# A change to a kernel

A Trainium2 kernel in Tile. Each change is traced through the code before it is run; then its result is given, and at the end why.

## The inputs

From the reference program:

~~~python
D_MODEL = 1024
BATCH = 1
SEQ = 256
DEPTH = 2
N_A = DEPTH // 2
N_B = DEPTH - N_A
PLE_DIM = 256
FOX_HEADS = 16
FOX_HEAD_DIM = D_MODEL // FOX_HEADS
FOX_IN = 3 * D_MODEL + FOX_HEADS
FOX_GATE_BIAS = 3.0
MLA_HEADS = 16
QK_NOPE_DIM = 128
QK_ROPE_DIM = 64
V_HEAD_DIM = 128
Q_LORA_RANK = 384
KV_LORA_RANK = 256
ROPE_THETA = 10000.0
D_FF = 2816
BLOCK_Q = 128
LN_EPS = 1e-5
RMS_EPS = 1e-6
ALPHA = (2 * DEPTH) ** 0.25
BETA = (8 * DEPTH) ** -0.25
kernel_name = 'yoco_fox_mla_macaron_deepnorm'
_drawn_inputs = setup_inputs
def setup_inputs(seed: int = 0) -> dict:
    key = jax.random.key(seed)
    ks = iter(jax.random.split(key, 32))
    f32 = jnp.float32
    def nrm(shape, fan_in, scale=1.0):
        return jax.random.normal(next(ks), shape, f32) * (scale * fan_in ** -0.5)
    def gain(shape):
        return 1.0 + 0.02 * jax.random.normal(next(ks), shape, f32)
    def small(shape, s=0.02):
        return s * jax.random.normal(next(ks), shape, f32)
    x = jax.random.normal(next(ks), (BATCH, SEQ, D_MODEL), f32)
    p = jax.random.normal(next(ks), (DEPTH, BATCH, SEQ, PLE_DIM), f32)
    ffn1_w_in = nrm((DEPTH, D_MODEL, 2 * D_FF), D_MODEL)
    ffn1_w_out = nrm((DEPTH, D_FF, D_MODEL), D_FF, BETA)
    ffn2_w_in = nrm((DEPTH, D_MODEL, 2 * D_FF), D_MODEL)
    ffn2_w_out = nrm((DEPTH, D_FF, D_MODEL), D_FF, BETA)
    ln_g = gain((DEPTH, 4, D_MODEL))
    ln_b = small((DEPTH, 4, D_MODEL))
    ple_w_gate = nrm((DEPTH, D_MODEL, D_MODEL), D_MODEL)
    ple_b_gate = small((DEPTH, D_MODEL))
    ple_w_proj = nrm((DEPTH, PLE_DIM, D_MODEL), PLE_DIM, BETA)
    fox_w_in = nrm((N_A, D_MODEL, FOX_IN), D_MODEL)
    fox_w_in = fox_w_in.at[:, :, 2 * D_MODEL:3 * D_MODEL].multiply(BETA)
    fox_b_f = FOX_GATE_BIAS + 0.5 * jax.random.normal(next(ks), (N_A, FOX_HEADS), f32)
    fox_w_o = nrm((N_A, D_MODEL, D_MODEL), D_MODEL, BETA)
    mla_w_dq = nrm((N_B, D_MODEL, Q_LORA_RANK), D_MODEL)
    mla_q_norm = gain((N_B, Q_LORA_RANK))
    mla_w_uq = nrm((N_B, Q_LORA_RANK, MLA_HEADS, QK_NOPE_DIM + QK_ROPE_DIM), Q_LORA_RANK)
    mla_w_o = nrm((N_B, MLA_HEADS * V_HEAD_DIM, D_MODEL), MLA_HEADS * V_HEAD_DIM, BETA)
    kv_w_down = nrm((D_MODEL, KV_LORA_RANK + QK_ROPE_DIM), D_MODEL)
    kv_norm = gain((KV_LORA_RANK,))
    kv_w_up = nrm((KV_LORA_RANK, MLA_HEADS, QK_NOPE_DIM + V_HEAD_DIM), KV_LORA_RANK)
    kv_w_up = kv_w_up.at[:, :, QK_NOPE_DIM:].multiply(BETA)
    return {'x': x, 'p': p,
            'ffn1_w_in': ffn1_w_in, 'ffn1_w_out': ffn1_w_out,
            'ffn2_w_in': ffn2_w_in, 'ffn2_w_out': ffn2_w_out,
            'ln_g': ln_g, 'ln_b': ln_b,
            'ple_w_gate': ple_w_gate, 'ple_b_gate': ple_b_gate, 'ple_w_proj': ple_w_proj,
            'fox_w_in': fox_w_in, 'fox_b_f': fox_b_f, 'fox_w_o': fox_w_o,
            'mla_w_dq': mla_w_dq, 'mla_q_norm': mla_q_norm, 'mla_w_uq': mla_w_uq, 'mla_w_o': mla_w_o,
            'kv_w_down': kv_w_down, 'kv_norm': kv_norm, 'kv_w_up': kv_w_up}
def setup_inputs(seed=0):
    import zlib
    import numpy as np
    out = dict(_drawn_inputs(seed))
    spreads = {}
    factors = {'ple_b_gate': 8.0, 'fox_b_f': 38.368, 'mla_q_norm': 8.0, 'kv_norm': 8.0}
    for name, (base, spread) in spreads.items():
        noise = np.random.default_rng([zlib.crc32(name.encode()), seed]).standard_normal(out[name].shape)
        drawn = base * np.exp(spread * noise) if base else spread * noise
        out[name] = __import__('jax').numpy.asarray(drawn.astype(out[name].dtype))
    for name, factor in factors.items():
        out[name] = (out[name] * factor).astype(out[name].dtype)
    return out
~~~

## The kernel

This version passes the check below. Parts that the changes do not touch are left out, as marked.

~~~python
import math
from collections import deque
from contextlib import ExitStack
import concourse.bass as bass
import concourse.tile as tile
from concourse import mybir
from concourse.masks import make_identity
from concourse._compat import with_exitstack
F32 = mybir.dt.float32
F32R = mybir.dt.float32r
AF = mybir.ActivationFunctionType
ALU = mybir.AluOpType
D = 1024
DFF = 2816
NCH = DFF // 256
PLE = 256
QR = 384
ALPHA = math.sqrt(2.0)
LN_EPS = 1e-5
RMS_EPS = 1e-6
NEG = -1e30
NSLOT = 10
NRAW = 3
DMA_NS = 4200.0
# ... lines 25 to 31 stand in the diff
SW_H01 = 2
SW_KD = 0
SWEEPS = (
    (((0, 0), (0, 1), (1, 0)),),
    (((0, 0), (1, 0)), ((0, 1),)),
# ... lines 37 to 40 left out
ENDS = ((0, 512), (512, 768), (768, 1024))
GROUPS = ((2, 3, 4), (5, 6, 7), (8, 9, 10))
VRING = ((0, 0), (1, 1), (1, 2), (2, 2))
ORDER = (
    "hold 1", "f 2", "dq 0 0", "dq 0 1", "dq 0 2", "dq 0 3", "dq 0 4", "dq 0 5", "f 2", "dq 0 6", "V 0 1",
    "dq 0 7", "dq 0 8", "dq 0 9", "dq 0 10", "f 1", "dq 0 11", "rms 0", "f 1", "V 0 0", "XT 1 0", "vlo 0 0",
    "vlo 0 1", "V 1 0", "dqs 0", "l", "f 1", "XT 1 1", "f 3", "dq 1 0", "dq 1 1", "dq 1 2", "dq 1 3", "cqT 0",
    "dq 1 4", "f 3", "dq 1 5", "dq 1 6", "dq 1 7", "dq 1 8", "dq 1 9", "dq 1 10", "dq 1 11", "qr 0 0", "rms 1",
    "dqs 1", "rope 0 0", "vlo 1 0", "V 1 1", "l", "cqT 1", "qr 0 1", "qr 1 0", "f 3", "rope 1 0", "exp", "zT 0",
    "gen 0", "gen 1", "zT 1", "f 3", "qr 1 1", "QK 0", "sm 0", "f 1", "l", "QK 1", "sm 1", "f 3", "div 1 0",
    "f 3", "div 0 0", "rc 0", "rot 0 0 0", "rot 0 1 0", "rot 0 2 0", "f 2", "vlo 1 1", "V 2 0", "f 2", "gen 2",
    "T 0", "gen 3", "f 1", "AV 0", "vlo 2 0", "rc 1", "rot 1 0 0", "rot 1 1 0", "rot 1 2 0", "a", "T 1", "f 4",
    "zs 0 0", "f 3", "f 4", "QK 2", "f 2", "zs 1 0", "y", "sm 2", "a", "f 3", "div 2 0", "O 0 1", "f 1", "AV 1",
    "f 4", "QK 3", "gen 4", "f 1", "O 0 0", "T 2", "sm 3", "a", "div 3 0", "l", "O 1 0", "O 1 1", "AV 2", "f 4",
    "a", "f 3", "gen 5", "T 3", "f 4", "l", "QK 4", "sm 4", "f 1", "f 1", "div 4 0", "f 1", "f 3", "f 1", "f 4",
    "O 2 1", "O 2 0", "AV 3", "f 2", "zU 0 0", "gen 6", "T 4", "a", "QK 5", "sm 5", "f 2", "div 5 0", "f 2",
    "l", "f 3", "O 3 0", "f 1", "V 2 1", "vlo 2 1", "f 4", "AV 4", "f 4", "O 3 1", "l", "gen 7", "T 5", "a",
    "QK 6", "sm 6", "f 2", "O 4 1", "div 6 0", "l", "f 1", "O 4 0", "f 4", "zU 1 0", "AV 5", "f 4", "T 6", "a",
    "QK 7", "sm 7", "f 4", "gen 8", "div 7 0", "l", "zU 0 1", "f 4", "gen 9", "f 4", "QK 8", "a", "AV 6", "T 7",
    "f 2", "O 5 0", "sm 8", "f 1", "O 5 1", "div 8 0", "f 3", "O 6 0", "f 4", "f 1", "V 3 0", "vlo 3 0", "f 3",
    "l", "AV 7", "gen 10", "f 1", "T 8", "a", "QK 9", "f 1", "f 1", "a", "O 7 0", "f 1", "sm 9", "l", "div 9 0",
    "AV 8", "zU 1 1", "f 1", "f 4", "gen 11", "f 2", "T 9", "a", "QK 10", "f 4", "sm 10", "l", "f 2", "O 8 0",
    "V 3 1", "div 10 0", "vlo 3 1", "AV 9", "f 4", "gen 12", "T 10", "a", "QK 11", "sm 11", "f 3", "div 11 0",
    "l", "f 1", "O 9 0", "AV 10", "f 4", "gen 13", "a", "QK 12", "T 11", "sm 12", "f 4", "a", "div 12 0", "f 2",
    "l", "O 10 0", "AV 11", "a", "gen 14", "T 12", "QK 13", "f 3", "sm 13", "l", "f 3", "div 13 0", "l",
    "O 11 0", "f 4", "f 2", "f 4", "a", "QK 14", "gen 15", "AV 12", "T 13", "sm 14", "f 1", "div 14 0", "l",
    "O 12 0", "AV 13", "O 6 1", "f 3", "QK 15", "f 3", "T 14", "f 4", "lend", "O 13 0", "sm 15", "f 1", "f 1",
    "div 15 0", "l", "AV 14", "O 7 1", "hold 0", "O 8 1", "hold 1", "f 3", "gb", "f 1", "T 15", "O 9 1",
# ... lines 69 to 71 left out
class Dummy:
    def __getattr__(self, _):
        return self
    def __call__(self, *a, **k):
        return self
    def __getitem__(self, _):
        return self
class Recorder:
    def __init__(self):
        self.seq = []
    def use(self, key):
        self.seq.append(key)
# ... lines 84 to 90 stand in the diff
        self.nc, self.raw_pool, self.pool, self.loads = nc, raw_pool, pool, loads
        seen = []
        self.groups = []
        for key in seq:
            g = group_of(key)
# ... lines 96 to 100 left out
        for key in seq:
            if key not in self.left:
                self.left[key] = 0
                members[group_of(key)].append(key)
            self.left[key] += 1
        self.order = [k for g in self.groups for k in members[g]]
        self.index = {k: i for i, k in enumerate(self.order)}
        self.last_of = {members[g][-1]: i for i, g in enumerate(self.groups)}
        self.raw, self.hl = {}, {}
        self.slots = [f"hl{i}" for i in range(NSLOT)]
        self.slot_of = {}
        self.kept = set()
        self.loaded = self.ready = 0
# ... lines 114 to 117 left out
        self.between = {}
        self.hold = False
        self.rest = None
        self.at = 0
    def load(self, n=NRAW):
        while self.loaded < len(self.groups) and self.loaded < self.done + n:
            g = self.groups[self.loaded]
            r = self.raw_pool.tile([128, 2048], F32, name="raw")
            self.loads(self.nc.sync, g, r, (1, 1, 2, 4)[min(self.loaded, 3)], self.between)
            self.raw[g] = r
            self.dma_t = max(self.dma_t, self.pe_t, self.dve_t) + DMA_NS * WIDTH.get(g[0], 2048) / 2048
            self.arrives[g] = self.dma_t + 2000
            self.loaded += 1
    def ahead(self):
        if self.ready == len(self.order) or not self.slots or self.rest is not None:
            return
        if self.arrives.get(group_of(self.order[self.ready]), 1e12) <= self.pe_t + 500:
            self.split(half=True)
    def fill(self, n):
        while self.ready < min(self.at + n, len(self.order)) and self.slots and group_of(self.order[self.ready]) in self.raw:
            self.split()
    def split_now(self):
        self.ahead()
        self.later()
    def later(self):
# ... lines 143 to 149 stand in the diff
        src, parts, n = unit_of(key, self.raw[group_of(key)])
        slot = self.slots.pop(0)
        self.slot_of[key] = slot
        w = self.pool.tile([128, 2, 1024], F32R, tag=slot, name=slot, bufs=1)
        hi, lo = w[:parts, 0, :n], w[:parts, 1, :n]
        shape = src.shape
        if len(shape) == 3:
            hi = hi.rearrange("p (a b) -> p a b", b=shape[2])
            lo = lo.rearrange("p (a b) -> p a b", b=shape[2])
        elif len(shape) == 4:
            hi = hi.rearrange("p (a b c) -> p a b c", b=shape[2], c=shape[3])
# ... lines 161 to 178 stand in the diff
            def rest():
                nc.vector.tensor_tensor(lo, src, hi.bitcast(F32), op=ALU.subtract)
                self.busy(dve=n)
                self.split_done(key, w)
# ... lines 183 to 189 stand in the diff
        self.hl[key] = w
        self.ready += 1
        if key in self.last_of:
            self.done = self.last_of[key] + 1
            self.load()
    def lend(self, *tags):
        self.retire()
        for t in tags:
            self.kept.discard(t)
            self.slots.append(t)
    def reclaim(self, *tags):
        for t in tags:
            if t in self.slots:
                self.slots.remove(t)
            self.kept.add(t)
    def retire(self):
        if self.pending is not None and self.left[self.pending] == 0:
            t = self.slot_of.pop(self.pending)
            if t not in self.kept:
                self.slots.append(t)
        self.pending = None
    def check(self, tag):
        self.retire()
        assert tag in self.kept and tag not in self.slot_of.values(), tag
    def busy(self, act=0, dve=0, pe=0):
# ... lines 215 to 220 left out
    def pair(self, n):
        self.busy(act=n)
        self.dve_t = max(self.dve_t, self.act_t + 100)
        self.busy(dve=n)
    def pump(self):
        if self.ready == len(self.order) or not self.slots or self.hold:
            return
        arrival = self.arrives.get(group_of(self.order[self.ready]), 1e12)
        if arrival <= self.pe_t + 500 and max(self.act_t, self.dve_t) <= self.pe_t + SLACK_NS:
            self.split()
    def use(self, key):
        self.retire()
        self.load()
        i = self.index[key]
        self.at = max(self.at, i + 1)
        while self.ready <= i:
            assert self.slots, (key, self.slot_of)
            self.split()
            self.pe_t = max(self.pe_t, self.dve_t)
        self.pump()
        self.left[key] -= 1
        self.pending = key
        return self.hl[key]
WIDTH = {"fvc": 1632, "kd": 1280, "dq": 1536, "kq": 1280, "kvv": 1024, "ff": 1024, "pb": 64}
def group_of(key):
    k = key[0]
    if k in ("win", "fv", "kd", "dq"):
        return key[:-1] + (key[-1] // 2,)
    if k in ("wout", "fvb", "fvc", "fk", "fq", "fo", "pg", "pp", "mo", "qr"):
        return key[:-1] + (key[-1] // 2,)
    if k in ("kvk", "qn"):
        return ("kq", key[-1])
    return key
def unit_of(key, raw):
    k, u = key[0], key[-1] % 2
    if k in ("win", "fv"):
        return raw.rearrange("p (k c) -> p k c", c=512)[:, 2 * u : 2 * u + 2, :], 128, 1024
    if k == "fvc":
        n = 816 if key[-1] < 2 else 544
        return raw[:, n * u : n * u + n], 128, n
    if k in ("wout", "fvb", "fo", "pg", "pp", "mo", "qr"):
        return raw[:, 1024 * u : 1024 * u + 1024], 128, 1024
    if k in ("fk", "fq"):
        return raw.rearrange("p (k c) -> p k c", c=256)[:, :, 128 * u : 128 * u + 128], 128, 1024
    if k == "pb":
        return raw[0:1, 0:1024], 1, 1024
    if k == "kd":
        return raw[:, 640 * u : 640 * u + 640], 128, 640
    if k == "dq":
        return raw[:, 768 * u : 768 * u + 768], 128, 768
    if k == "qn":
        return raw[:, 512:1280], 128, 768
    if k == "kvv":
        return raw[:, 0:1024], 128, 1024
    if k == "kvk":
# ... lines 276 to 353 stand in the diff
def cols(ap):
    if isinstance(ap, Dummy):
        return 0
    return math.prod(ap.shape[1:])
def pbcast(row, n):
    return bass.AP(tensor=row.tensor, offset=row.offset, ap=[[0, 128], [1, n]])
class Trunk:
    def __init__(self, nc, pools, a, S, rec):
        self.nc, self.a, self.S = nc, a, S
        self.sb, self.ps = pools
        self.rec = rec
        self.bg = deque()
        self.setup()
    def tl(self, shape, dt, tag, bufs):
        return self.sb.tile(shape, dt, tag=tag, name=tag, bufs=bufs)
    def own(self, shape, dt, tag):
        self.S.check(tag)
        return self.tl(shape, dt, tag, 1)
    def bank(self, tag):
        bufs = {"y": 4, "h": 2, "tr": 2}[tag]
        return self.ps.tile([128, 512], F32, tag=tag, name=tag, bufs=bufs)
    def dma(self, out, in_):
        if not self.rec:
            self.nc.sync.dma_start(out, in_)
    def use(self, key):
        w = self.S.use(key)
        if self.bg:
            self.bg.popleft()()
        return w
# ... lines 383 to 385 left out
    def setup(self):
        nc = self.nc
        one = lambda shape, dt, name: self.tl(shape, dt, name, 1)
        self.x = [one([128, D], F32, f"x{t}") for t in range(2)]
        self.ident = one([128, 128], F32, "ident")
        self.mask = one([128, 384], F32, "mask")
        self.mhalf = one([128, 1], F32, "mhalf")
        self.ones = one([128, 128], F32R, "ones")
# ... lines 394 to 405 stand in the diff
        nc.gpsimd.memset(self.mhalf, -0.5)
        nc.scalar.activation(warm, self.mhalf, AF.Silu)
        if not self.rec:
            make_identity(nc, self.ident)
        for c0 in (0, 256):
            nc.gpsimd.affine_select(
                out=self.mask[:, c0 : c0 + 128], in_=self.mask[:, c0 : c0 + 128],
# ... lines 413 to 419 stand in the diff
            self.nc.tensor.matmul(hot[:, 0:384], self.mask[:, 0:128], self.mask, start=True, stop=True)
# ... lines 421 to 429 stand in the diff
        mm(out, lhsT(0), rhs(1), False, False)
        mm(out, lhsT(1), rhs(0), False, stop)
        self.S.pump()
    def mm(self, out, lhsT, rhs, start, stop):
        self.nc.tensor.matmul(out, lhsT, rhs, start=start, stop=stop)
        self.S.busy(pe=cols(out))
    def transpose(self, out, in_):
        self.nc.tensor.transpose(out, in_, self.ident)
        self.S.busy(pe=256)
    def parts(self, hi, lo, src):
        self.nc.scalar.activation(hi, src, AF.Copy)
        self.nc.vector.tensor_tensor(lo, src, hi.bitcast(F32), op=ALU.subtract)
        self.S.pair(cols(src))
    def transposed(self, t, src, halves=(0, 1), ring="tr"):
        for h in halves:
            tr = self.bank(ring)
            for i in range(4):
                k = 4 * h + i
                self.transpose(
                    tr[:, 128 * i : 128 * i + 128], src[:, 128 * k : 128 * k + 128])
            self.parts(
                self.xT[:, t, 0, 4 * h : 4 * h + 4, :], self.xT[:, t, 1, 4 * h : 4 * h + 4, :],
                tr.rearrange("p (k c) -> p k c", c=128),
            )
    def XT(self, t, halves=(0, 1)):
        self.transposed(t, self.x[t], halves)
    def moving(self, ps, t, name, width, at=None, what=None, sweeps=0):
        order = [(u, terms) for terms in SWEEPS[sweeps] for u in range(4)]
        count = 0
        for n, (u, ps_) in enumerate(order):
            if at is not None and count >= at:
                what()
                at = None
            count += 2 * len(ps_)
            w = self.use(name + (u,))
            for kk in range(2):
                k = 2 * u + kk
                for i, j in ps_:
                    self.mm(
                        ps, self.xT[:, t, i, k, :], w[:, j, width * kk : width * kk + width],
# ... lines 470 to 472 left out
    def load_gb(self, li, i):
        self.gb = self.tl([128, 2, D], F32, "gb", 1)
        if not self.rec:
            self.dma(self.gb[:, 0, :], pbcast(self.a["ln_g"][li, i], D))
            self.dma(self.gb[:, 1, :], pbcast(self.a["ln_b"][li, i], D))
    def ln_stats(self, st, t, c0, w, y, alpha):
        nc = self.nc
        xs = self.x[t][:, c0 : c0 + w]
        nc.vector.scalar_tensor_tensor(xs, xs, alpha, y, op0=ALU.mult, op1=ALU.add)
        nc.vector.bn_stats(st, xs)
        self.S.busy(dve=2 * w)
    def ln_apply(self, t, st, eps, last=False):
# ... lines 485 to 491 left out
        self.S.busy(dve=1200 + 4 * 512)
        if last:
            todo = [(0, 0, 512), (0, 512, 1024)] + [(1, c0, c1) for c0, c1 in ENDS]
        else:
            todo = [(i, 512 * n, 512 * n + 512) for n in range(2) for i in range(2)]
        for i, c0, c1 in todo:
            xs = self.x[t][:, c0:c1]
            nc.vector.scalar_tensor_tensor(
                xs, xs, rs if i else mv[:, 0:1], self.gb[:, i, c0:c1],
                op0=ALU.mult if i else ALU.subtract, op1=ALU.add if i else ALU.mult,
# ... lines 502 to 507 left out
    def ffn(self, li, which, lni, kv=False, ple=False, at=None, cold=False):
        nc, S = self.nc, self.S
        at = at or {}
        y = [[self.bank("y") for n in range(2)] for t in range(2)]
        g, gT = {}, {}
        def H(c, t, at=None, what=None, sweeps=0):
            ps = self.bank("h")
            self.moving(ps, t, ("win", li, which, c), 512, at, what, sweeps)
# ... lines 516 to 565 stand in the diff
            gt = g[c][:, 256 * t : 256 * t + 256]
            nc.scalar.activation(gt, ps[:, 0:256], AF.Silu)
            nc.vector.tensor_tensor(gt, gt, ps[:, 256:512], op=ALU.mult)
            self.S.busy(act=256, dve=256)
        def T(c, ring):
            tr = self.bank(ring)
            for t in range(2):
                for kt in range(2):
                    self.transpose(
                        tr[:, 256 * kt + 128 * t : 256 * kt + 128 * t + 128],
                        g[c][:, 256 * t + 128 * kt : 256 * t + 128 * kt + 128],
                    )
            o = self.tl([128, 2, 512], F32R, "g4", 5)
            self.parts(o[:, 0, :], o[:, 1, :], tr)
            gT[c] = o
        def HT(c, what=None):
# ... lines 582 to 588 stand in the diff
                    k = 2 * u + kk
                    o = ps[b // 2][:, 256 * (b % 2) : 256 * (b % 2) + 256]
                    col = slice(512 * kk + 128 * b, 512 * kk + 128 * b + 128)
                    self.mm3(
# ... lines 593 to 598 stand in the diff
            self.S.busy(act=512, dve=512)
            o = self.tl([128, 2, 512], F32R, "g4", 5)
            self.parts(o[:, 0, :], o[:, 1, :], gt)
            gT[c] = o
        def W(c, ts, what=None):
            for kt in range(2):
                w = self.use(("wout", li, which, 2 * c + kt))
                for t in ts:
                    for n in range(2):
                        if kt == 1 and what:
                            what(n)
                        self.mm3(
# ... lines 611 to 613 left out
                            c == 0 and kt == 0, c == NCH - 1 and kt == 1,
                        )
        both = (0, 1)
        if kv:
            self.kv_down(0)
        if cold:
            first()
        else:
            H(0, 0, sweeps=SW_H00)
            H(1, 0, HAT, lambda: self.XT(1), SW_H10)
            if kv:
                self.kv_down(1)
            H(0, 1, sweeps=SW_H01)
            H(1, 1)
        n = NCH
        def spare(ring):
            tr = self.bank(ring)
# ... lines 631 to 639 stand in the diff
        for i, group in enumerate((((1,) + GROUPS[0]) if cold else GROUPS[0],) + GROUPS[1:]):
            for c in group:
                for f in at.get(c, ()):
                    f()
                if c == 4:
                    self.load_gb(li, lni)
                HT(c, turns[i] if c == group[0] else None)
            if i == 1 and kv:
                self.flush()
                self.kv_transpose_rope()
            if i == 2 and ple:
                self.ple_project(li)
            while late and (late[0] <= group[-1]) and not (i == 0 and late[0] == 1 and not cold):
                W(late.pop(0), both)
        for c in range(n - STAG, n):
            W(c, (0,))
        self.ln(0, y[0], 2 * ALPHA, 4 * LN_EPS)
        for c in range(n - STAG, n):
            W(c, (1,), (lambda h: self.XT(0, (h,))) if c == n - 1 else None)
# ... lines 659 to 678 stand in the diff
        self.pj = self.own([128, 4, 512], F32, "ota")
        for t in range(2):
            for n in range(2):
                ps = self.bank(("h", "tr")[n])
                for k in range(2):
                    w = self.use(("pp", li, k))
# ... lines 685 to 688 left out
                nc.scalar.activation(self.pj[:, 2 * t + n, :], ps, AF.Copy)
    def ple(self, li, last):
        nc, S = self.nc, self.S
        y, st = {}, {}
        def bias(t, blocks):
            w = self.use(("pb", li))
            for c0, c1 in blocks:
                y[t, c0] = self.bank("y")
                self.mm(y[t, c0][:, 0 : c1 - c0], self.ones, w[:, 0, c0:c1], True, False)
        def gate(t, k, blocks):
            w = self.use(("pg", li, k))
            for c0, c1 in blocks:
                self.mm3(
                    y[t, c0][:, 0 : c1 - c0], lambda i: self.xT[:, t, i, k, :],
                    lambda i: w[:, i, c0:c1], False, k == 7,
                )
        def post(t, c0, c1):
# ... lines 706 to 712 left out
            self.S.busy(act=c1 - c0, dve=c1 - c0)
# ... lines 714 to 720 left out
        for c0, c1 in full:
# ... lines 722 to 744 left out
        for c0, c1 in blocks:
# ... lines 746 to 749 left out
    def fox(self, li):
        nc, S, a = self.nc, self.S, self.a
# ... lines 752 to 758 left out
        def VB(t, what=None):
# ... lines 760 to 772 left out
        def VC(t, at={}):
# ... lines 774 to 787 left out
        def ws(key, out, at={}, hold=False):
# ... lines 789 to 800 left out
        fs = self.own([128, 2048], F32, "fs")
# ... lines 802 to 857 left out
        def gates_transpose():
            tr = self.bank("tr")
# ... lines 860 to 872 left out
        qk = self.own([128, 2, 2, 512], F32R, "qk")
        OT = [self.own([128, 4, 2, 256], F32R, tag) for tag in ("ota", "otb")]
        def gen(j, key, c0, at={}, hold=False):
# ... lines 876 to 883 left out
        def QK(j, ring):
            sb = [self.bank(ring) for _ in range(2)]
            half = [slice(0, 64), slice(64, 128)]
# ... lines 887 to 901 left out
        def softmax(j):
# ... lines 903 to 906 left out
            pair = self.tl([128, 768], F32, "P", 2)
            P = [pair[:, 384 * s : 384 * s + 384] for s in range(2)]
# ... lines 909 to 939 left out
        def T(j):
            P = st.pop(j)
            o = self.tl([128, 2, 768], F32R, "PT", 1)
            b0, b1 = self.bank("tr"), self.bank("tr")
            for s in range(2):
                for q in range(2):
                    nc.tensor.transpose(
                        b0[:, 256 * s + 128 * q : 256 * s + 128 * q + 128],
                        P[s][:, 128 * q : 128 * q + 128], self.ident,
                    )
            self.parts(o[:, 0, 0:512], o[:, 1, 0:512], b0)
            for s in range(2):
                self.transpose(b1[:, 128 * s : 128 * s + 128], P[s][:, 256:384])
            self.parts(o[:, 0, 512:768], o[:, 1, 512:768], b1[:, 0:256])
            PT[j] = o
# ... lines 955 to 1017 left out
        S.hold = False
# ... lines 1019 to 1044 left out
        nc.scalar.activation(junk, src, AF.Square, accum_out=ss)
# ... lines 1046 to 1049 left out
        nc, S = self.nc, self.S
        ps = self.bank("h")
# ... lines 1052 to 1084 left out
    def kv_transpose(self):
# ... lines 1086 to 1091 left out
    def mla(self, li):
        nc, S, a = self.nc, self.S, self.a
# ... lines 1094 to 1101 left out
        qk = self.own([128, 2, 2, 512], F32R, "qk")
        dqb, dqr = {}, {}
        def dq(t, n):
# ... lines 1105 to 1190 left out
        def zT_first(t, ring="tr"):
            tr = self.bank(ring)
# ... lines 1193 to 1209 left out
        def zT_last(t, q, ring="tr"):
            tr = self.bank(ring)
# ... lines 1212 to 1249 left out
        def softmax(h):
# ... lines 1251 to 1253 left out
            P = self.tl([128, 768], F32, "P", 2)[:, 0:384]
# ... lines 1255 to 1280 left out
        def T(h):
            P = st.pop(h)
            b = self.bank("tr")
            for i in range(3):
                self.transpose(b[:, 128 * i : 128 * i + 128], P[:, 128 * i : 128 * i + 128])
            o = self.tl([128, 2, 384], F32R, "PT", 1)
            self.parts(o[:, 0, :], o[:, 1, :], b[:, 0:384])
            PT[h] = o
# ... lines 1289 to 1293 left out
        def AV(h):
# ... lines 1295 to 1299 left out
            for m, (i, jj) in enumerate(((0, 0), (0, 1), (1, 0))):
                self.mm(
                    ps[:, 0:256], v[0, g][:, i, c : c + 128], o[:, jj, 0:256], m == 0, False
                )
            for m, (i, jj) in enumerate(((0, 0), (0, 1), (1, 0))):
                self.mm(
# ... lines 1306 to 1308 left out
            self.parts(ot[:, 0, :], ot[:, 1, :], ps[:, 0:256])
        y = [[None] * 2 for _ in range(2)]
        def O(h, t):
            w = self.use(("mo", h))
# ... lines 1313 to 1317 left out
        def room():
            for t in range(2):
                for n in range(2):
                    y[t][n] = self.bank("y")
        def hold(x):
            S.hold = bool(x)
        steps = dict(
            dq=dq, rms=rms, dqs=dq_scale, cqT=cq_transpose, V=V, vlo=vlo, qr=q_rope, rope=rope, rc=rope_copy, rot=rotate, zT=zT_first,
            zs=z_split, zU=zT_last, gen=gen, QK=QK, sm=softmax, div=divide, T=T, AV=AV, O=O, y=room, hold=hold,
            f=S.fill, a=S.ahead, l=S.later, XT=lambda t, n: self.XT(t, (n,)),
            exp=lambda: self.ready_for(AF.Exp), gb=lambda: self.load_gb(li, 1),
            lend=lambda: S.lend("qk"), ln=lambda t: self.ln(t, y[t], ALPHA, LN_EPS),
        )
        for step in ORDER:
            f, *x = step.split()
            steps[f](*map(int, x))
        S.lend("ota", "otb", "fs")
    def run(self):
        S = self.S
        keep = lambda *t: (lambda: S.reclaim(*t))
        ple = lambda li: {
# ... lines 1339 to 1345 stand in the diff
        self.kv_setup()
        self.ple(0, False)
        S.reclaim("fs")
        self.ffn(1, "ffn1", 0, kv=True, at={8: [keep("qk", "ota", "otb")]})
        self.mla(1)
        self.ffn(1, "ffn2", 2, ple=True, at=ple(1))
        self.load_gb(1, 3)
        self.ple(1, True)
@with_exitstack
def tile_trunk(ctx: ExitStack, tc: tile.TileContext, a):
    nc = tc.nc
    sb = ctx.enter_context(tc.tile_pool(name="sb", bufs=1))
    raw = ctx.enter_context(tc.tile_pool(name="raw", bufs=NRAW))
    ps = ctx.enter_context(tc.tile_pool(name="ps", bufs=1, space=bass.MemoryType.PSUM))
# ... lines 1360 to 1376 stand in the diff
    cos, sin = np.cos(ang).astype(np.float32), np.sin(ang).astype(np.float32)
    return np.ascontiguousarray(
        np.stack([np.concatenate([cos, cos], 1), np.concatenate([-sin, sin], 1)], 1)
    )
def kernel(**inputs):
    import numpy as _np
    import concourse.bacc as _bacc
    import concourse.tile as _tile
    from concourse import mybir as _mybir
# ... lines 1386 to 1392 stand in the diff
        aps[name] = nc.dram_tensor(
            f"in_{name}_dram", v.shape, _mybir.dt.from_np(v.dtype), kind="ExternalInput"
        ).ap()
    aps["out"] = nc.dram_tensor("out_0_dram", (1, 256, 1024), _mybir.dt.float32, kind="ExternalOutput").ap()
    with _tile.TileContext(nc) as tc:
# ... lines 1398 to 1400 left out
~~~

## The check

Each version is built for the chip and then run in the instruction-level simulator with its race detector on. The run must end, and the outputs must be finite and agree with the reference within bounds. A version can fail by a data race, a semaphore race, a deadlock, NaN or inf, wrong values, a read of memory that it has not written, or a refusal by the build. The simulator fills memory that was never written with NaN and refuses most reads of bytes that still belong to an earlier tile. Tile gives a tile its slot at its first write; tiles of one tag take their slots in the order in which the code first writes them, while other ready work may be reordered; a deadlock over slots is found when the kernel is built.

## Change 1, to the kernel above

~~~diff
--- before.py
+++ after.py
@@ -25,7 +25,6 @@
 SLACK_NS = 1600.0
 STAG = 3
 HAT = 12
-FINE = 4
 QUIET = {("fk", 0): 0, ("fq", 0): 0, ("fk", 1): 3, ("fq", 1): 0}
 SW_H00 = 0
 SW_H10 = 1
@@ -84,7 +83,7 @@
         return Dummy()
     def pump(self, *a, **k):
         pass
-    lend = reclaim = check = load = busy = pair = split = ahead = later = split_now = fill = pump
+    lend = reclaim = check = load = busy = pair = split = split_pieces = ahead = later = split_now = fill = pump
     between, hl, hold = {}, {}, False
 class Stream:
     def __init__(self, nc, raw_pool, pool, loads, seq):
@@ -143,7 +142,7 @@
         if self.rest is not None:
             f, self.rest = self.rest, None
             f()
-    def split(self, between=lambda: None, half=False):
+    def split(self, half=False):
         self.later()
         nc = self.nc
         key = self.order[self.ready]
@@ -161,18 +160,13 @@
             lo = lo.rearrange("p (a b c) -> p a b c", b=shape[2], c=shape[3])
         t = self.arrives[group_of(key)]
         self.act_t, self.dve_t = max(self.act_t, t), max(self.dve_t, t)
-        def part(c):
-            nc.scalar.activation(hi[:, c], src[:, c], AF.Copy)
-            nc.vector.tensor_tensor(lo[:, c], src[:, c], hi[:, c].bitcast(F32), op=ALU.subtract)
-        if self.ready < FINE:
-            self.hl[key] = w
-            part(slice(0, 1))
-            between()
-            part(slice(1, 2))
-        elif key[0] == "pb":
+        def both():
+            nc.scalar.activation(hi, src, AF.Copy)
+            nc.vector.tensor_tensor(lo, src, hi.bitcast(F32), op=ALU.subtract)
+        if key[0] == "pb":
             nc.gpsimd.memset(w[:, 0, :].bitcast(F32), 0.0)
             lo = w[32:33, 0, :n]
-            part(slice(None))
+            both()
         elif half:
             nc.scalar.activation(hi, src, AF.Copy)
             self.busy(act=n)
@@ -183,7 +177,24 @@
             self.rest = rest
             return
         else:
-            part(slice(None))
+            both()
+        self.pair(n)
+        self.split_done(key, w)
+    def split_pieces(self, key, todo):
+        nc = self.nc
+        assert key == self.order[self.ready]
+        src, _, n = unit_of(key, self.raw[group_of(key)])
+        slot = self.slots.pop(0)
+        self.slot_of[key] = slot
+        w = self.pool.tile([128, 2, 1024], F32R, tag=slot, name=slot, bufs=1)
+        hi, lo = (w[:, i, :].rearrange("p (a b) -> p a b", b=512) for i in range(2))
+        for x in todo:
+            if callable(x):
+                x()
+                continue
+            k, c = x[0], slice(*x[1:])
+            nc.scalar.activation(hi[:, k, c], src[:, k, c], AF.Copy)
+            nc.vector.tensor_tensor(lo[:, k, c], src[:, k, c], hi[:, k, c].bitcast(F32), op=ALU.subtract)
         self.pair(n)
         self.split_done(key, w)
     def split_done(self, key, w):
@@ -276,78 +287,30 @@
         return raw[:, 0:512], 128, 512
     raise KeyError(key)
 def make_loads(a):
-    def rows(ap, k0, n):
-        return ap[k0 * 128 : (k0 + n) * 128, :].rearrange("(k p) c -> p k c", p=128)
     def loads(q, g, raw, fine, between):
         k, i = g[0], g[-1]
         if k == "win":
-            w = a[g[2]][0][g[1]]
-            c = g[3]
-            r = raw.rearrange("p (k c) -> p k c", c=512)
-            n = fine
-            for k0 in range(0, 4, n):
-                if n == 1 and (i, k0) in between:
-                    between[i, k0]()
-                for s in range(2):
-                    c0 = DFF * s + 256 * c
-                    q.dma_start(
-                        r[:, k0 : k0 + n, 256 * s : 256 * s + 256], rows(w[:, c0 : c0 + 256], 4 * i + k0, n)
-                    )
-        elif k == "fv":
-            w = a["fox_w_in"][0]
-            q.dma_start(raw.rearrange("p (k c) -> p k c", c=512), rows(w[:, 2048:2560], 4 * i, 4))
+            w = a[g[2]][0][g[1], g[3], i]
+            for k0 in range(0, 4, fine):
+                between.pop((i, k0), lambda: None)()
+                c = slice(512 * k0, 512 * (k0 + fine))
+                q.dma_start(raw[:, c], w[:, c])
+        elif k == "wout":
+            q.dma_start(raw, a[g[2]][1][g[1], i])
+        elif k in ("fv", "fo", "mo", "fk", "fq"):
+            q.dma_start(raw, a[k][i])
         elif k == "fvb":
-            w = a["fox_w_in"][0]
-            q.dma_start(raw.rearrange("p (k c) -> p k c", c=256), rows(w[:, 2560:2816], 0, 8))
-        elif k == "fvc":
-            w = a["fox_w_in"][0]
-            n = 6 - 4 * i
-            q.dma_start(raw[:, 0 : 272 * n].rearrange("p (k c) -> p k c", c=272), rows(w[:, 2816:3088], 6 * i, n))
-        elif k in ("fk", "fq"):
-            w = a["fox_w_in"][0]
-            c = (1024 if k == "fk" else 0) + 256 * i
-            q.dma_start(raw.rearrange("p (k c) -> p k c", c=256), rows(w[:, c : c + 256], 0, 8))
-        elif k in ("wout", "fo", "pg", "pp", "mo"):
-            if k == "wout":
-                w = a[g[2]][1][g[1]]
-            elif k == "fo":
-                w = a["fox_w_o"][0]
-            elif k == "mo":
-                w = a["mla_w_o"][0]
-            elif k == "pg":
-                w = a["ple_w_gate"][g[1]]
-            else:
-                w = a["ple_w_proj"][g[1]]
-            q.dma_start(raw.rearrange("p (k c) -> p k c", c=1024), rows(w, 2 * i, 2))
+            q.dma_start(raw, a[k])
+        elif k in ("fvc", "qr"):
+            w = a[f"{k}{i}"]
+            q.dma_start(raw[:, 0 : w.shape[1]], w)
+        elif k in ("pg", "pp"):
+            q.dma_start(raw, a[k][g[1], i])
         elif k == "pb":
             q.dma_start(raw[0:1, 0:1024], a["ple_b_gate"][g[1] : g[1] + 1, :])
-        elif k == "kd":
-            q.dma_start(raw[:, 0:1280].rearrange("p (k c) -> p k c", c=320), rows(a["kv_w_down"], 4 * i, 4))
-        elif k == "dq":
-            q.dma_start(raw[:, 0:1536].rearrange("p (k c) -> p k c", c=384), rows(a["mla_w_dq"][0], 4 * i, 4))
-        elif k == "qr":
-            w = a["mla_w_uq"][0]
-            for s in range(2):
-                kk = 2 * i + s
-                if kk < 3:
-                    q.dma_start(
-                        raw[:, 1024 * s : 1024 * s + 1024].rearrange("p (h d) -> p h d", d=64),
-                        w[128 * kk : 128 * kk + 128, :, 128:192],
-                    )
-        elif k == "kvv":
-            w = a["kv_w_up"]
-            for kk in range(2):
-                q.dma_start(
-                    raw[:, 512 * kk : 512 * kk + 512].rearrange("p (h d) -> p h d", d=128),
-                    w[128 * kk : 128 * kk + 128, 4 * i : 4 * i + 4, 128:256],
-                )
-        elif k == "kq":
-            for kk in range(5):
-                w, r = (a["kv_w_up"], kk) if kk < 2 else (a["mla_w_uq"][0], kk - 2)
-                q.dma_start(
-                    raw[:, 256 * kk : 256 * kk + 256].rearrange("p (h d) -> p h d", d=128),
-                    w[128 * r : 128 * r + 128, 2 * i : 2 * i + 2, 0:128],
-                )
+        elif k in ("kd", "dq", "kvv", "kq"):
+            w = a[k][i]
+            q.dma_start(raw[:, 0 : w.shape[1]], w)
         else:
             raise KeyError(g)
     return loads
@@ -394,12 +357,10 @@
         self.xT = one([128, 2, 2, 8, 128], F32R, "xT")
         self.rope = one([128, 2, 2, 64], F32, "rope")
         nc.gpsimd.memset(self.mask, 0.0)
-        self.load_x(0, 0)
-        x = lambda t, q: lambda: self.load_x(t, q)
-        self.S.between = {
-            (0, 1): x(1, 0), (0, 2): x(0, 1), (0, 3): x(1, 1),
-            (1, 0): x(0, 2), (1, 1): x(1, 2), (1, 2): x(0, 3), (1, 3): x(1, 3),
-        }
+        self.xraw = self.tl([128, 8, 256], F32, "fs", 1)
+        self.load_xt(0, 1, nc.scalar)
+        x = lambda *k: lambda: self.load_xt(*k, nc.sync)
+        self.S.between = {(0, 1): x(1, 2), (0, 2): x(2, 4), (1, 0): x(4, 8)}
         self.S.load(2)
         self.spin(2)
         warm = self.tl([128, 1], F32, "ss", 2)
@@ -413,7 +374,7 @@
                 pattern=[[-1, 128]], compare_op=ALU.is_ge, fill=NEG, base=0, channel_multiplier=1,
             )
         nc.gpsimd.memset(self.ones.bitcast(F32), 1.0)
-        self.S.lend("ota", "otb", "qk", "fs")
+        self.S.lend("ota", "otb", "qk")
     def spin(self, n):
         hot = self.bank("y")
         for _ in range(n):
@@ -421,9 +382,12 @@
     def ready_for(self, func):
         warm = self.tl([128, 1], F32, "ss", 2)
         self.nc.scalar.activation(warm, self.mhalf, func)
-    def load_x(self, t, q):
-        c = slice(256 * q, 256 * q + 256)
-        self.dma(self.x[t][:, c], None if self.rec else self.a["x"][0, 128 * t : 128 * t + 128, c])
+    def load_xt(self, k0, k1, q):
+        if not self.rec:
+            q.dma_start(self.xraw[:, k0:k1, :], self.a["xt"][:, k0:k1, :])
+    def load_x(self):
+        for t in range(2):
+            self.dma(self.x[t], None if self.rec else self.a["x"][0, 128 * t : 128 * t + 128, :])
     def mm3(self, out, lhsT, rhs, start, stop):
         mm = self.mm
         mm(out, lhsT(0), rhs(0), start, False)
@@ -516,50 +480,34 @@
             act(c, t, ps)
         def first():
             ps = [self.bank("h") for _ in range(2)]
-            def part(t, k, w):
-                for i, j in SWEEPS[4][0]:
-                    self.mm(
-                        ps[t], self.xT[:, t, i, k, :], w[:, j, 512 * (k % 2) : 512 * (k % 2) + 512],
-                        k == 0 and (i, j) == (0, 0), k == 7 and (i, j) == SWEEPS[4][0][-1],
+            key = lambda u: ("win", li, which, 0, u)
+            def xs(k):
+                def f():
+                    self.parts(
+                        self.xT[:, :, 0, k, :], self.xT[:, :, 1, k, :],
+                        self.xraw[:, k, :].rearrange("p (t c) -> p t c", c=128),
                     )
-            def turn(t, q):
-                tr = self.bank("tr")
-                c = slice(2 * q, 2 * q + 2)
-                for i in range(2):
-                    k = 2 * q + i
-                    self.transpose(tr[:, 128 * i : 128 * i + 128], self.x[t][:, 128 * k : 128 * k + 128])
-                self.parts(
-                    self.xT[:, t, 0, c, :], self.xT[:, t, 1, c, :],
-                    tr[:, 0:256].rearrange("p (k c) -> p k c", c=128),
-                )
+                return f
             S.hold = True
-            turn(0, 0)
-            self.spin(2)
-            old = None
             for u in range(4):
-                key = ("win", li, which, 0, u)
-                def mid():
-                    turn(1, u)
-                    if u:
-                        part(1, 2 * u - 1, old)
-                    part(0, 2 * u, S.hl.get(key, Dummy()))
-                S.split(mid)
-                if self.rec:
-                    mid()
-                w = old = self.use(key)
-                if u < 3:
-                    turn(0, u + 1)
-                else:
+                halves = ((0, 0, 256), (0, 256, 512)) if u == 0 else ((0, 0, 512),)
+                S.split_pieces(key(u), (xs(2 * u),) + halves + (xs(2 * u + 1), (1, 0, 512)))
+            S.lend("fs")
+            for u in range(4):
+                w = self.use(key(u))
+                for kk in range(2):
+                    k = 2 * u + kk
+                    for i, j in ((0, 0), (1, 0), (0, 1)):
+                        for b in range(4):
+                            self.mm(
+                                ps[b // 2][:, 256 * (b % 2) : 256 * (b % 2) + 256],
+                                w[:, j, 512 * kk + 128 * b : 512 * kk + 128 * b + 128], self.xT[:, :, i, k, :],
+                                (k, i, j, b % 2) == (0, 0, 0, 0), (k, j, b % 2) == (7, 1, 1),
+                            )
+                if u:
                     S.split()
-                part(0, 2 * u + 1, w)
-                if u == 3:
-                    act(0, 0, ps[0])
-                    S.split()
-                part(1, 2 * u, w)
-            S.split()
-            part(1, 7, w)
             S.hold = False
-            act(0, 1, ps[1])
+            close(0, ps)
         def act(c, t, ps):
             if c not in g:
                 g[c] = self.tl([128, 768], F32, "P", 2) if c == 0 else self.tl([128, 512], F32, "g4", 5)
@@ -582,7 +530,7 @@
             ring = "tr" if c % 2 == cold else "h"
             ps = [self.bank(ring) for _ in range(2)]
             for u in range(4):
-                if u == 1 + (cold and c == 1) and what:
+                if u == 1 and what:
                     what()
                 w = self.use(("win", li, which, c, u))
                 for kk, b in ((kk, b) for kk in range(2) for b in range(4)):
@@ -593,6 +541,8 @@
                         o, lambda i: w[:, i, col], lambda i: self.xT[:, :, i, k, :],
                         k == 0 and b % 2 == 0, k == 7 and b % 2 == 1,
                     )
+            close(c, ps)
+        def close(c, ps):
             gt = self.tl([128, 768], F32, "P", 2)[:, 0:512]
             nc.scalar.activation(gt, ps[0], AF.Silu)
             nc.vector.tensor_tensor(gt, gt, ps[1], op=ALU.mult)
@@ -631,9 +581,9 @@
             for k in range(4):
                 self.transpose(tr[:, 128 * k : 128 * k + 128], self.ident)
         turns = (
-            lambda: T(0, "h"),
+            None if cold else lambda: T(0, "h"),
             lambda: spare("h") if cold else T(1, "tr"),
-            self.kv_transpose if kv else self.ple_transpose if ple else lambda: spare("tr" if cold else "h"),
+            self.kv_transpose if kv else self.ple_split if ple else lambda: spare("tr" if cold else "h"),
         )
         late = [0, 1, 2, 3, 4] if cold else [0, 2, 3, 4, 1]
         late += list(range(5, n - STAG))
@@ -659,20 +609,10 @@
         self.ln(1, y[1], 2 * ALPHA, 4 * LN_EPS)
     def ple_load(self, li):
         self.ple_p = self.tl([128, 512], F32, "g4", 5)
-        for t in range(2):
-            self.dma(
-                self.ple_p[:, 256 * t : 256 * t + 256],
-                None if self.rec else self.a["p"][li, 0, 128 * t : 128 * t + 128, :],
-            )
-    def ple_transpose(self):
-        nc = self.nc
-        pt = self.ple_p
-        tr = self.bank("h")
-        for i in range(4):
-            c = slice(128 * i, 128 * i + 128)
-            self.transpose(tr[:, c], pt[:, c])
+        self.dma(self.ple_p, None if self.rec else self.a["pt"][li])
+    def ple_split(self):
         self.ple_pT = self.tl([128, 2, 512], F32R, "g4", 5)
-        self.parts(self.ple_pT[:, 0, :], self.ple_pT[:, 1, :], tr)
+        self.parts(self.ple_pT[:, 0, :], self.ple_pT[:, 1, :], self.ple_p)
     def ple_project(self, li):
         nc = self.nc
         pT = self.ple_pT
@@ -1339,7 +1279,7 @@
             4: [keep("ota")],
             6: [lambda: self.ple_load(li)],
         }
-        self.ffn(0, "ffn1", 0, at={8: [keep("qk", "fs")]}, cold=True)
+        self.ffn(0, "ffn1", 0, at={3: [self.load_x], 8: [keep("qk", "fs")]}, cold=True)
         self.fox(0)
         self.ffn(0, "ffn2", 2, ple=True, at=ple(0))
         self.load_gb(0, 3)
@@ -1360,17 +1300,46 @@
     ctx.enter_context(tc.manual_schedule())
     a = dict(a)
     for n in ("ffn1", "ffn2"):
-        a[n] = (a[n + "_w_in"], a[n + "_w_out"])
+        a[n] = (a[n + "_in"], a[n + "_out"])
     r = Recorder()
     d = Dummy()
     Trunk(d, (d, d), d, r, True).run()
     S = Stream(nc, raw, sb, make_loads(a), r.seq)
     Trunk(nc, (sb, ps), a, S, False).run()
-_INS = [
-    "x", "p", "ffn1_w_in", "ffn1_w_out", "ffn2_w_in", "ffn2_w_out", "ln_g", "ln_b",
-    "ple_w_gate", "ple_b_gate", "ple_w_proj", "fox_w_in", "fox_b_f", "fox_w_o",
-    "mla_w_dq", "mla_q_norm", "mla_w_uq", "mla_w_o", "kv_w_down", "kv_norm", "kv_w_up",
-]
+_INS = ["x", "ln_g", "ln_b", "ple_b_gate", "fox_b_f", "mla_q_norm", "kv_norm"]
+def _packed(np, a):
+    def tiles(w, k):
+        r, c = w.shape
+        return w.reshape(r // (128 * k), k, 128, c).transpose(0, 2, 1, 3).reshape(r // (128 * k), 128, k * c)
+    o = {}
+    for n in ("ffn1", "ffn2"):
+        w = a[n + "_w_in"].reshape(2, 2, 4, 128, 2, NCH, 256)
+        o[n + "_in"] = w.transpose(0, 5, 1, 3, 2, 4, 6).reshape(2, NCH, 2, 128, 2048)
+        o[n + "_out"] = np.stack([tiles(w, 2) for w in a[n + "_w_out"]])
+    w = a["fox_w_in"][0]
+    o["fq"], o["fk"] = (
+        np.concatenate([tiles(w[:, c : c + 256], 8) for c in range(c0, c0 + 1024, 256)]) for c0 in (0, 1024)
+    )
+    o["fv"] = tiles(w[:, 2048:2560], 4)
+    o["fvb"] = tiles(w[:, 2560:2816], 8)[0]
+    o["fvc0"] = tiles(w[0:768, 2816:3088], 6)[0]
+    o["fvc1"] = tiles(w[768:1024, 2816:3088], 2)[0]
+    o["fo"] = tiles(a["fox_w_o"][0], 2)
+    o["mo"] = tiles(a["mla_w_o"][0], 2)
+    o["pg"] = np.stack([tiles(w, 2) for w in a["ple_w_gate"]])
+    o["pp"] = np.stack([tiles(w, 2) for w in a["ple_w_proj"]])
+    o["kd"] = tiles(a["kv_w_down"], 4)
+    o["dq"] = tiles(a["mla_w_dq"][0], 4)
+    w = a["mla_w_uq"][0]
+    r = w[:, :, 128:192].reshape(384, 1024)
+    o["qr0"], o["qr1"] = tiles(r[0:256], 2)[0], tiles(r[256:384], 1)[0]
+    u = a["kv_w_up"]
+    o["kvv"] = np.concatenate([tiles(u[:, h : h + 4, 128:256].reshape(256, 512), 2) for h in range(0, 16, 4)])
+    n = np.concatenate([u[:, :, 0:128], w[:, :, 0:128]], 0)
+    o["kq"] = np.concatenate([tiles(n[:, h : h + 2].reshape(640, 256), 5) for h in range(0, 16, 2)])
+    o["xt"] = a["x"][0].T.reshape(8, 128, 256).transpose(1, 0, 2)
+    o["pt"] = a["p"][:, 0].reshape(2, 2, 128, 2, 128).transpose(0, 4, 1, 3, 2).reshape(2, 128, 512)
+    return o
 def _rope_tables(np):
     inv = np.float32(10000.0) ** (-np.arange(32, dtype=np.float32) * np.float32(2.0 / 64))
     ang = np.arange(256, dtype=np.float32)[:, None] * inv[None, :].astype(np.float32)
@@ -1386,7 +1355,9 @@
     from concourse.bass_utils import run_bass_kernel_spmd as _run
     nc = _bacc.Bacc("TRN2", target_bir_lowering=False, num_devices=1)
     arrays, aps = {}, {}
-    given = {n: _np.ascontiguousarray(inputs[n]) for n in _INS}
+    given = {n: inputs[n] for n in _INS}
+    given.update(_packed(_np, inputs))
+    given = {n: _np.ascontiguousarray(v) for n, v in given.items()}
     given["rope"] = _rope_tables(_np)
     for name, v in given.items():
         arrays[f"in_{name}_dram"] = v
~~~

### Trace

1. The diff, in order.
 - `FINE` goes; `Recorder` gains a no-op `split_pieces`; `split` loses `between` and its fine branch, and `part(c)` becomes `both()`.
 - `split_pieces` is new: pops a slot, writes a `hlN` tile in pieces.
 - `loads` reads prepacked DRAM arrays into `raw`.
 - `setup` loads transposed x into `xraw` (tag `fs`, [128,8,256]); `fs` is no longer lent there; `load_x` is whole-row.
 - `first` computes chunk 0 in transposed form into two `h` banks; `close` is split from `HT`; `turns[0]` is None when cold.
 - `ple_transpose` becomes `ple_split`; `load_x` moves to c = 3; `_INS` shrinks and `_packed` builds the arrays.

2. `both()` in the `pb` branch. Does it write the right `lo`? `lo = w[32:33, 0, :n]` is assigned before `both()` runs, and the closure reads the variable at call time. The subtract's inputs `src` and `hi` both start at partition 0, so the Vector engine's rule on start quadrants is met.

3. The first weights. Recorded keys begin with u = 0..3 of ("win",0,"ffn1",0,u), giving groups i = 0 and i = 1. `S.load(2)` takes both with `fine` = 1. Group 0: k0 = 1 pops (0,1) and loads x chunk 1; k0 = 2 pops (0,2) and loads chunks 2..3. Group 1: k0 = 0 pops (1,0) and loads chunks 4..7. Chunk 0 goes on the scalar queue. All eight chunks of `xraw` are written, each once, in disjoint bytes, before any read in the code.

4. Packing of `win`: reshape (2,2,4,128,2,11,256) is (layer, i, k, p, s, c, col); transpose(0,5,1,3,2,4,6) gives (layer, c, i, p, k, s, col). Column in `raw` is 512k + 256s + col, the old `r[:, k0, 256 * s...]`. Index `[g[1], g[3], i]` is layer, chunk, half. Piece `512 * k0` matches.

5. The other arrays. `tiles(w, k)` puts row 128(kG + j) + p at [G, p, j·c + col].
 - `wout`: 2816/256 = 11 groups of 2048. `fv`: (2,128,2048). `fq` and `fk`: four of 2048, from columns 0 and 1024 as before.
 - `fvb` is [128,2048]; `fvc0` 6·272 = 1632; `fvc1` 2·272 = 544, equal to `n` in `unit_of`.
 - `fo` has 4 groups, `mo` 8, `pg` (2,4,128,2048), `pp` (2,1,128,2048).
 - `kd` 4·320 = 1280; `dq` 4·384 = 1536; `kvv` 2·512 = 1024; `qr0` 2048 and `qr1` 1024.
 - `kq`: 256 + 384 = 640 rows, five blocks of 256 = 1280; `qn` reads 512:1280, blocks 2..4, the query rows.
 All land where the old loads put them.

6. `xt`: x.T reshaped (8,128,256), transposed to [p, k, token]. `xs(k)` views 256 tokens as (t c) and writes `xT[:, :, 0, k, :]` and `[:, :, 1, k, :]`, shape [128,2,128] on both sides. Layout of `xT` is [p, t, part, k, c], as `transposed` wrote it.

7. `split_pieces`. Does `assert key == self.order[self.ready]` hold? `ready` is 0 on entry; `spin` and `setup` print no split, and each `split_done` adds one. Pieces for u = 0: x chunk 0, columns 0:256, 256:512 of k = 0, x chunk 1, then k = 1 whole; all 1024 columns of hi and lo are written. For u = 3: chunks 6 and 7, both k whole. After key 1, `done` = 1 and `load()` takes groups 2 and 3; group 3 reuses the raw buffer of group 0, whose readers are already emitted, so Tile can order it and no cycle forms.

8. Tag `fs`. Could the stream use it while `xraw` is read? It is in neither `slots` nor `kept` until `S.lend("fs")`, which follows all eight `xs`. A later weight tile with that tag is first written after, and Tile waits for the earlier tile's readers. Both tiles are 8 KiB per partition, so space does not grow.

9. Matmuls of `first`. Start fires at (k,i,j,b%2) = (0,0,0,0): b = 0 on `ps[0]`, b = 2 on `ps[1]`. As the Trainium skill's PSUM page states, a first matmul clears the written-bits of the whole bank, and a later one without the flag overwrites where bits are clear; b = 1 and b = 3 therefore overwrite their columns. MATMULs run in program order, so the start is first. The middle trip k = 3 accumulates with both flags false. At k = 7, term (0,1), b = 1 and 3 carry stop, the last write to each bank. Terms are hi·hi, x-lo·w-hi, x-hi·w-lo. Blocks 0,1 are the gate (s = 0), 2,3 the up half, as `close` takes them.

10. Stream in `first`. At u = 1..3 one `S.split()` runs each, on units 4, 5, 6 of groups 2, 2, 3, both loaded. Slots at that time are hl4..hl9, ota, otb, qk, fs plus retired ones, so the pop succeeds. `use` only pumps when `hold` is false.

11. `close(0, ps)`: `gt` in `P`, `gT[0]` in `g4`. `HT(1)` uses ring `tr`; `HT(2)` ring `h`, after `close(0)` has read both `h` banks. `gT` 0..4 fill the five `g4` buffers, then W(0)..W(4) read them before HT(5) takes a sixth. With `turns[0]` None, `if u == 1 and what` is skipped, and no cold code reads `g[0]`.

12. `self.x`: is it read before `load_x` at c = 3? Cold `ffn` no longer transposes `x`; its first printed reader is `ln` after the W of the last group. Each half is written fully by one DMA.

13. `ple_split`: `pt` column is 256t + 128j + token with partition the PLE index; the old transpose of block i = 2t + j gave the same. `ple_p` and `ple_pT` take `g4` buffers in the old order; one `h` bank fewer is used.

14. `reclaim("qk","fs")` at c = 8: a unit holding `fs` then is used within HT(8..10) and the W steps and retires without returning the tag, so `own` for `fs` closes. Where `ota` and `otb` are reclaimed for `fox` is left out; nothing printed shows a clash.

15. Weighed: packing, start flags and slot lifetimes all agree. The riskiest new access is the reuse of `fs` after `xraw`, closed by `S.lend("fs")` standing after the last `split_pieces`. The remaining doubt is tag checks in unprinted lines. A pass is the forecast.

Verdict before the run: it passes the check (chance of passing: 86 in 100).

### Result

The version passed the check.

## Why change 1 passed

A near version deadlocked:

~~~text
DeadlockException: Deadlock detected!
Tile fs_456 (needed by I-457, InstActivation from kernel.py::164) is waiting for a slot of tag 'fs' (without tag= or offset=, a tile's tag is its name) of pool 'sb' (bufs=1); all of that tag's slots are held by fs_75.
Tile raw_459 (needed by I-461, InstDMACopy from kernel.py::297) is waiting for a slot of tag 'raw' (without tag= or offset=, a tile's tag is its name) of pool 'raw' (bufs=3); all of that tag's slots are held by raw_351, raw_368, raw_418.
If the tiles on a line above must be live at the same time, raise bufs= for their tag or give some of them another tag.
  line 1368, in kernel: with _tile.TileContext(nc) as tc:
~~~

From that version to this one:

~~~diff
--- before.py
+++ after.py
@@ -293,5 +293,5 @@
             w = a[g[2]][0][g[1], g[3], i]
             for k0 in range(0, 4, fine):
-                between.get((i, k0), lambda: None)()
+                between.pop((i, k0), lambda: None)()
                 c = slice(512 * k0, 512 * (k0 + fine))
                 q.dma_start(raw[:, c], w[:, c])
~~~

The easiest break is the set of x loads hooked onto weight loads. `self.S.between` holds keys (0, 1), (0, 2) and (1, 0), with no layer or chunk in them, while `loads` runs for every "win" group and the old guard `n == 1` is gone. `fine` is 1, 1, 2, then 4. The group 2 load (chunk 1, i = 0, `fine` 2) meets (0, 2) again; group 3 and later "win" groups with i = 1 meet (1, 0) at k0 = 0.

`between.pop((i, k0), lambda: None)()` empties each key in the first two groups, so `xraw` gets no later DMA. Its last accessors are then the reads in `xs`, all issued before `S.lend("fs")`, and the slot can pass to a weight tile.

With `get`, `load_xt` writes `xraw` again long after that lend. The Tile notes say that a tile's release depends on all its accessors, so `fs_75` stays held by a DMA that the code issues after the new `fs` tile. The message agrees: `fs_456` waits on `fs_75` at I-457, and `raw_459` waits for raw slots. The message does not name the holding DMA. It is likely one hooked to a later "win" load with i = 1, since such a DMA stands behind I-461 on the same sync queue; one issued just before I-461 would not wait for it. The circle is then: that DMA waits behind I-461, I-461 waits for a raw slot, and the raw slot likely waits for the split at I-457, which waits for `fs_75`.

On a chip. No chip run of this version is shown, and a pass in the simulator leaves that open.

The trace in hindsight. The forecast was right, but step 15 credits "closed by `S.lend("fs")` standing after the last `split_pieces`". That is not enough: the deadlocked near version has the same line, and `pop` is what also removes later writers.

Step 3 decided it: it ran `pop` for groups 0 and 1 and found each chunk written once, but did not test groups 2 and 3, whose (0, 2) and (1, 0) would match again if the keys were not removed. Step 8 considered only the readers of `xraw`.

Step 12, "Cold `ffn` no longer transposes `x`", is false: `self.XT(0, (h,))` still runs in the last W, after `ln` and after `load_x`.

Step 14 rested on left-out lines and a guess about which unit holds `fs`; the result settles its tag doubt for this build.

To carry over. When a hook table keyed by position inside a group serves every later group, run the key match for later groups too. A repeated hook that touches a tile whose tag was lent can keep that slot held and deadlock the build.
